# A change to a kernel

A Trainium2 kernel in Tile. Each change is traced through the code before it is run; then its result is given, and at the end why.

## The inputs

From the reference program:

~~~python
D_MODEL = 2048
BATCH = 1
SEQ = 512
DEPTH = 2
DEC_BATCH = 8
DEC_SEQ = 8
PAST_LEN = 4096
PAGE_SIZE = 128
D_MIX = D_MODEL
POOL_WIDTH = D_MIX // 2
POOL_WINDOWS = (2, 4, 8, 16)
POOL_GROUPS = len(POOL_WINDOWS)
POOL_GROUP_DIM = POOL_WIDTH // POOL_GROUPS
POOL_BUF = max(POOL_WINDOWS) - 1
RET_WIDTH = D_MIX - POOL_WIDTH
RET_HEADS = 4
RET_DK = RET_WIDTH // RET_HEADS
RET_DV = RET_WIDTH // RET_HEADS
RET_CHUNK = 128
ROPE_BASE = 10000.0
PLE_DIM = 256
EPS = 1e-6
SPLITS = (POOL_WIDTH, 2 * POOL_WIDTH, 2 * POOL_WIDTH + RET_HEADS * RET_DK,
          2 * POOL_WIDTH + 2 * RET_HEADS * RET_DK, 2 * POOL_WIDTH + 2 * RET_HEADS * RET_DK + RET_WIDTH)
IN_COLS = 2 * POOL_WIDTH + 2 * RET_HEADS * RET_DK + 2 * RET_WIDTH
kernel_name = "hybrid_pool_retention_decoder_step"
_drawn_inputs = setup_inputs
def setup_inputs(seed: int = 0) -> dict:
    key = jax.random.key(seed)
    ks = jax.random.split(key, 20)
    f32 = jnp.float32
    nrm = lambda k, shape, s: jax.random.normal(k, shape, f32) * s
    return {
        "x_prompt": nrm(ks[0], (BATCH, SEQ, D_MODEL), 1.0),
        "x_sample": nrm(ks[1], (DEC_BATCH, DEC_SEQ, D_MODEL), 1.0),
        "state_ret": nrm(ks[2], (DEPTH, DEC_BATCH, RET_HEADS, RET_DK, RET_DV), 0.5),
        "state_pool": nrm(ks[3], (DEPTH, DEC_BATCH, POOL_BUF, POOL_WIDTH), 1.0),
        "p_prompt": nrm(ks[4], (DEPTH, BATCH, SEQ, PLE_DIM), 1.0),
        "p_sample": nrm(ks[5], (DEPTH, DEC_BATCH, DEC_SEQ, PLE_DIM), 1.0),
        "w_in": nrm(ks[6], (DEPTH, D_MODEL, IN_COLS), D_MODEL ** -0.5),
        "w_pool": nrm(ks[7], (DEPTH, POOL_GROUPS, POOL_GROUP_DIM, POOL_GROUP_DIM), POOL_GROUP_DIM ** -0.5),
        "pool_scale": 1.0 + nrm(ks[8], (DEPTH, POOL_WIDTH), 0.02),
        "w_out": nrm(ks[9], (DEPTH, D_MIX, D_MODEL), D_MIX ** -0.5),
        "pre_g": 1.0 + nrm(ks[10], (DEPTH, D_MODEL), 0.02),
        "post_g": 1.0 + nrm(ks[11], (DEPTH, D_MODEL), 0.02),
        "w_ple": nrm(ks[12], (DEPTH, PLE_DIM, D_MODEL), PLE_DIM ** -0.5),
        "ple_g": 1.0 + nrm(ks[13], (DEPTH, D_MODEL), 0.02),
        "w_ple_gate": nrm(ks[14], (DEPTH, D_MODEL, D_MODEL), D_MODEL ** -0.5),
        "b_ple_gate": nrm(ks[15], (DEPTH, D_MODEL), 0.02),
    }
def setup_inputs(seed=0):
    import zlib
    import numpy as np
    out = dict(_drawn_inputs(seed))
    spreads = {}
    factors = {'pool_scale': 12.669, 'post_g': 7.836, 'ple_g': 15.225, 'b_ple_gate': 8.0}
    for name, (base, spread) in spreads.items():
        noise = np.random.default_rng([zlib.crc32(name.encode()), seed]).standard_normal(out[name].shape)
        drawn = base * np.exp(spread * noise) if base else spread * noise
        out[name] = __import__('jax').numpy.asarray(drawn.astype(out[name].dtype))
    for name, factor in factors.items():
        out[name] = (out[name] * factor).astype(out[name].dtype)
    return out
~~~

## The kernel

This version passes the check below. Parts that the changes do not touch are left out, as marked.

~~~python
from contextlib import ExitStack
import concourse.bass as bass
import concourse.tile as tile
from concourse import mybir
from concourse._compat import with_exitstack
F32 = mybir.dt.float32
F32R = mybir.dt.float32r
I32 = mybir.dt.int32
AF = mybir.ActivationFunctionType
ALU = mybir.AluOpType
PSUM = bass.MemoryType.PSUM
P = 128
L = 2
KT = 16
NP = 512
NB = 8
NS = 8
NT = NP + NB * NS
HN = NT // 2
NH = 4
DK = 256
WINDOWS = (2, 4, 8, 16)
BUF = 15
SEG = BUF + NS
EW = BUF + NP + NB * SEG
EPS = 1e-6
HB = 32
def halves(ap):
    return ap.rearrange("p (a b) -> p a b", a=2)
@with_exitstack
def decoder_kernel(ctx: ExitStack, tc: tile.TileContext, a, decay8):
# ... lines 32 to 38 stand in the diff
        return sb.tile(list(shape), dt, tag=f"m{i}", name=f"m{i}", bufs=1)
    class Ring:
        def __init__(self, first, n):
            self.first, self.n, self.i = first, n, 0
        def tile(self, shape=(P, NT), dt=F32):
            t = slot(self.first + self.i, shape, dt)
            self.i = (self.i + 1) % self.n
            return t
    def tmp():
        return buf("tmp")
    def load_const(name, shape):
        t = sb.tile(shape, F32, name="c_" + name)
        nc.sync.dma_start(out=t, in_=a[name])
        return t
    ones = sb.tile([P, P], F32, name="ones")
    nc.vector.memset(ones, 1.0)
    def dram(name, n=KT):
        return [tc.dram_tile([P, NT], F32, name=f"{name}{i}") for i in range(n)]
    x_dram, m_dram = dram("x"), [dram(f"m{l}") for l in range(L)]
    ple_dram = [dram(f"ple{l}") for l in range(L)]
    gate_dram = [dram(f"gate{l}") for l in range(L)]
    proj_dram = [dram(f"proj{l}", 48) for l in range(L)]
    def split(hi, lo, src, scale=None):
        if scale is None:
            nc.scalar.copy(hi, src)
            nc.vector.tensor_tensor(out=lo, in0=src, in1=hi.bitcast(F32), op=ALU.subtract)
        else:
            nc.scalar.activation(hi, src, AF.Copy, scale=scale)
            nc.vector.scalar_tensor_tensor(
                out=lo, in0=src, scalar=scale, in1=hi.bitcast(F32), op0=ALU.mult, op1=ALU.subtract
            )
    def load_weights(src):
        raw = buf("raw", (P, 16, P))
        nc.sync.dma_start(out=raw, in_=src)
        return raw
    def split_part(src):
        hi = buf("wh", (P, 4, P), F32R)
        lo = buf("wl", (P, 4, P), F32R)
        split(hi, lo, src)
        return hi, lo
    def split_weights(raw, first, n):
        parts = [split_part(raw[:, c:c + 4]) for c in range(first, first + n, 4)]
        return [(parts[k // 4][0][:, k % 4], parts[k // 4][1][:, k % 4]) for k in range(n)]
    def mm3(out, wh, wl, xh, xl, start, stop, **kw):
        nc.tensor.matmul(out, wh, xh, start=start, stop=False, **kw)
# ... lines 84 to 94 stand in the diff
                for h in range(2):
                    nc.tensor.matmul(
                        acc[:, h, :HN], u, v[:, h * HN:(h + 1) * HN],
                        start=(i == 0 and passno == 0), stop=(i == n - 1 and passno == 2),
                    )
        return acc[:, :, :HN]
    def operands(xs):
        ops = {n: [] for n in ("b11", "t1", "t2", "t3", "t4", "b21", "b22")}
        for j in range(4):
            x1, x2 = xs(2 * j), xs(2 * j + 1)
            b11, b12 = x1[:, :HN], x1[:, HN:]
            b21, b22 = x2[:, :HN], x2[:, HN:]
            o = slot(j, (P, 2, HN), F32R)
            split(o[:, 0], o[:, 1], b11)
            ops["b11"].append((o[:, 0], o[:, 1]))
            t12 = tmp()
            nc.vector.tensor_tensor(out=t12[:, :HN], in0=b12, in1=b11, op=ALU.subtract)
            nc.vector.tensor_tensor(out=t12[:, HN:], in0=b22, in1=t12[:, :HN], op=ALU.subtract)
            t34 = tmp()
            nc.vector.tensor_tensor(out=t34[:, :HN], in0=b22, in1=b12, op=ALU.subtract)
            nc.vector.tensor_tensor(out=t34[:, HN:], in0=b21, in1=t12[:, HN:], op=ALU.subtract)
            for base, src, n1, n2 in ((4, t12, "t1", "t2"), (12, t34, "t3", "t4"), (20, x2, "b21", "b22")):
                hi, lo = slot(base + 2 * j, (P, NT), F32R), slot(base + 2 * j + 1, (P, NT), F32R)
                split(hi, lo, src)
                ops[n1].append((hi[:, :HN], lo[:, :HN]))
                ops[n2].append((hi[:, HN:], lo[:, HN:]))
        return ops
    def unit(raw, ops, d0, d1, first):
        a11, a12, a21, a22 = (raw[:, 4 * i:4 * i + 4] for i in range(4))
        def combine(x, y, op, eng):
            s = buf("S", (P, 4, P))
            eng.tensor_tensor(out=s, in0=x, in1=y, op=op)
            return s
        def product(out, w, xs, start):
            wh, wl = split_part(w)
            for j, (xh, xl) in enumerate(xs):
                mm3(out, wh[:, j], wl[:, j], xh, xl, start and j == 0, j == 3, skip_group_check=True)
        def put(dst, src):
            if first:
                nc.scalar.copy(dst, src)
            else:
                nc.vector.tensor_tensor(out=dst, in0=dst, in1=src, op=ALU.add)
        def add(dst, src):
            nc.vector.tensor_tensor(out=dst, in0=dst, in1=src, op=ALU.add)
        acc = acc_tile()
        p, q = acc[:, 0, :HN], acc[:, 1, :HN]
        c11, c12, c21, c22 = d0[:, :HN], d0[:, HN:], d1[:, :HN], d1[:, HN:]
# ... lines 142 to 165 stand in the diff
    def rsqrt(out, sums, n):
        v, t = tmp(), tmp()
        nc.vector.tensor_scalar(halves(v), sums, 1.0 / n, EPS, op0=ALU.mult, op1=ALU.add)
        nc.vector.tensor_scalar(out.bitcast(I32), v.bitcast(I32), 1, None, op0=ALU.logical_shift_right)
        nc.vector.tensor_scalar(out.bitcast(I32), out.bitcast(I32), -1.0, float(0x5F3759DF), op0=ALU.mult, op1=ALU.add)
        for _ in range(3):
            nc.vector.scalar_tensor_tensor(out=t, in0=out, scalar=-0.5, in1=out, op0=ALU.mult, op1=ALU.mult)
            nc.vector.tensor_tensor(out=t, in0=t, in1=v, op=ALU.mult)
            nc.vector.scalar_tensor_tensor(out=out, in0=t, scalar=1.5, in1=out, op0=ALU.add, op1=ALU.mult)
    def square_into(acc, src, first):
        if first:
            nc.scalar.activation(acc, src, AF.Square)
        else:
            sq = tmp()
            nc.scalar.activation(sq if src.shape == sq.shape else halves(sq), src, AF.Square)
            nc.gpsimd.tensor_tensor(out=acc, in0=acc, in1=sq, op=ALU.add)
    vec = {n: load_const(n, [P, L, KT]) for n in ("pre_g", "post_g", "ple_g", "b_gate")}
    vec["pool_scale"] = load_const("pool_scale", [P, L, 8])
    consts = {}
# ... lines 185 to 192 stand in the diff
        for b in range(NB):
            bg, r = divmod(b, 4)
            rows = slice(32 * r, 32 * r + 32)
            s0 = s0_ring.tile((P, 2, DK))
            nc.sync.dma_start(out=s0, in_=a["state_ret"][l, b, h].rearrange("(t p) e -> p t e", p=P))
            for dt in range(2):
                nc.tensor.matmul(po_s[rows, bg], qrep[:, dt, b * 32:b * 32 + 32], s0[:, dt], start=(dt == 0), stop=(dt == 1))
            sp = bank((P, 2, DK))
            for dt in range(2):
                nc.tensor.matmul(sp[:, dt], kst[rows, bg, dt * P:(dt + 1) * P], vst[rows, bg], start=True, stop=True)
            nc.vector.scalar_tensor_tensor(out=s0, in0=s0, scalar=decay8[h], in1=sp, op0=ALU.mult, op1=ALU.add)
            nc.sync.dma_start(out=a["new_ret_s"][l, b, h].rearrange("(t p) e -> p t e", p=P), in_=s0)
    pairs = []
    for h in range(NH):
        pairs += [8 + h, 12 + h, 16 + h, 20 + h]
    groups = (3, 2, 1, 0)
    for g in groups:
        pairs += [g, 4 + g]
# ... lines 211 to 217 stand in the diff
            nc.scalar.activation(t, t, AF.Copy, scale=vec["pre_g"][:, l, k:k + 1])
            return t
# ... lines 220 to 226 stand in the diff
                i = 28 + 2 * (k - 8)
                hi, lo = slot(i, (P, NT), F32R), slot(i + 1, (P, NT), F32R)
                split(hi, lo, t, scale=vec["pre_g"][:, l, k:k + 1])
                r2.append((hi, lo))
            rB = buf("long")
            rsqrt(rB, bcast_sum(ss), KT * P)
            cos, sin = buf("long"), buf("long")
            nc.sync.dma_start(out=cos, in_=a["cos"])
            nc.sync.dma_start(out=sin, in_=a["sin"])
            nc.vector.tensor_tensor(out=cos, in0=cos, in1=rB, op=ALU.mult)
# ... lines 237 to 279 stand in the diff
            nc.gpsimd.tensor_tensor(out=x[0], in0=x[0], in1=u[1], op=ALU.subtract)
            nc.gpsimd.tensor_tensor(out=x[1], in0=x[1], in1=u[0], op=ALU.add)
# ... lines 282 to 288 stand in the diff
                yield g
        def split_prompt(x):
            out = []
            for t in x:
                hi, lo = b_ring.tile((P, NP), F32R), b_ring.tile((P, NP), F32R)
                split(hi, lo, t[:, :NP])
                out.append((hi, lo))
            return out
        def by_batch(t):
            return t.rearrange("p d (b t) -> p (d b) t", t=NS)
# ... lines 299 to 305 stand in the diff
            st = buf("u", (P, 2, 256))
            rep = st.rearrange("p d (b r t) -> p (d b) r t", r=4, t=NS)
            top, low = (slice(0, 2), slice(2, 4)) if hi_at == (0, 1) else (slice(0, 4, 2), slice(1, 4, 2))
            both = [P, 16, 2, NS]
            nc.scalar.copy(hi, t)
            hb = by_batch(hi.bitcast(F32)).unsqueeze(2).broadcast_to(both)
            nc.scalar.copy(rep[:, :, top], hb)
            nc.vector.tensor_tensor(out=rep[:, :, low], in0=by_batch(t).unsqueeze(2).broadcast_to(both), in1=hb, op=ALU.subtract)
            tp = bank((P, 2, DK))
            for bg in range(2):
                for dt in range(2):
                    nc.tensor.transpose(tp[:, bg, dt * P:(dt + 1) * P], st[:, dt, bg * P:(bg + 1) * P], consts["ident"])
            out = buf("u", (P, 2, DK), F32R)
            nc.scalar.copy(out, tp)
            return out
        def token_major(x, scale=None):
            out = []
            for j2 in range(2):
                tp = bank((P, 2, DK))
                for j in range(2):
                    for dt in range(2):
                        c = (2 * j2 + j) * P
                        nc.tensor.transpose(tp[:, j, dt * P:(dt + 1) * P], x[dt][:, c:c + P], consts["ident"])
# ... lines 329 to 337 left out
        def head(h):
            ident = consts["ident"]
            mask = buf("mask", (P, 640))
            nc.sync.dma_start(out=mask, in_=a["mask_p"][:, h])
            q = rotary(8 + h)
            qs = split_prompt(q)
            qd = sample_part(q, "qdec_s", h)
            qrep = buf("u", (P, 2, 256))
            nc.scalar.copy(
                qrep.rearrange("p d (b r t) -> p (d b) r t", r=4, t=NS),
                by_batch(qd).unsqueeze(2).broadcast_to([P, 16, 4, NS]),
            )
            k = rotary(12 + h)
            ks = split_prompt(k)
            kst = sample_rows(sample_part(k, "kdec_s", h), (0, 2))
            v = [rot_ring.tile() for _ in range(2)]
            for i, t in enumerate(columns(16 + h)):
                nc.vector.tensor_tensor(out=v[i], in0=t, in1=rB, op=ALU.mult)
            vt = token_major(v)
            vc = buf("smp", (P, 2, 64))
            for e in range(2):
                nc.scalar.copy(vc[:, e], v[e][:, NP:])
            vst = sample_rows(vc, (0, 1))
            tp = bank((P, 512))
            for dt in range(2):
# ... lines 363 to 369 stand in the diff
                sp = bank((P, 512))
                for dt in range(2):
                    mm3(sp[:, :n], ks[dt][0][:, j * P:(j + 1) * P], ks[dt][1][:, j * P:(j + 1) * P],
                        qs[dt][0][:, c0:], qs[dt][1][:, c0:], dt == 0, dt == 1)
                m0 = c0 - j * P + P
                sm = tmp()
                nc.vector.tensor_tensor(out=sm[:, :n], in0=sp[:, :n], in1=mask[:, m0:m0 + n], op=ALU.mult)
                sth, stl = st_ring.tile((P, NP), F32R), st_ring.tile((P, NP), F32R)
                split(sth[:, :n], stl[:, :n], sm[:, :n])
                for e in range(2):
                    mm3(po[:, e, c0:], vt[j][0][:, e * P:(e + 1) * P], vt[j][1][:, e * P:(e + 1) * P],
                        sth[:, :n], stl[:, :n], j == 0, j == 3)
            o = [rot_ring.tile() for _ in range(2)]
            for e in range(2):
                nc.scalar.copy(o[e][:, :NP], po[:, e])
            pss = bank((P, 512))
            for dt in range(2):
                nc.tensor.matmul(pss[:64, :64], k[dt][:, NP:], q[dt][:, NP:], start=(dt == 0), stop=(dt == 1))
            sts = buf("sts", (64, 64))
            nc.vector.tensor_tensor(out=sts, in0=pss[:64, :64], in1=consts["mask_s"][:, h], op=ALU.mult)
            pot = bank((P, 2, 64))
            for e in range(2):
# ... lines 392 to 398 stand in the diff
            pot = bank((P, 2, 2, P))
            for e in range(2):
                for bg in range(2):
                    nc.tensor.transpose(pot[:, e, bg], osb[:, bg, e * P:(e + 1) * P], ident)
            for e in range(2):
                os = o[e][:, NP:].rearrange("p (b t) -> p b t", t=NS)
                new = pot[:, e].rearrange("p g (b r t) -> p (g b) r t", r=4, t=NS)[:, :, 0]
                nc.vector.tensor_tensor(out=os, in0=os, in1=new, op=ALU.add)
            sq, sq2 = tmp(), tmp()
            nc.scalar.activation(sq, o[0], AF.Square)
            nc.scalar.activation(sq2, o[1], AF.Square)
            nc.gpsimd.tensor_tensor(out=sq, in0=sq, in1=sq2, op=ALU.add)
            ro = tmp()
            rsqrt(ro, bcast_sum(sq), DK)
            for e in range(2):
                nc.vector.tensor_tensor(out=o[e], in0=o[e], in1=ro, op=ALU.mult)
            kt = token_major(k, scale=consts["kdec"][:, h])
            sf = bank((P, 2, DK))
            for dt in range(2):
                for j in range(4):
                    mm3(sf[:, dt], kt[j][0][:, dt * P:(dt + 1) * P], kt[j][1][:, dt * P:(dt + 1) * P],
# ... lines 420 to 423 left out
            for i, g in enumerate(silu_gates(20 + h)):
                nc.vector.tensor_tensor(out=o[i], in0=o[i], in1=g, op=ALU.mult)
                nc.sync.dma_start(out=m_dram[l][8 + 2 * h + i], in_=o[i])
        def pool_group(g):
# ... lines 428 to 431 left out
            es = buf("u", (P, 2, NB, SEG))
            nc.sync.dma_start(out=es, in_=a["state_pool"][l, :, 2 * g:2 * g + 2])
            xs = []
            for i, t in enumerate(columns(g)):
                e = buf("d", (P, BUF + NP))
                nc.vector.memset(e[:, :BUF], 0.0)
                nc.vector.tensor_tensor(out=e[:, BUF:], in0=t[:, :NP], in1=rB[:, :NP], op=ALU.mult)
                nc.vector.tensor_tensor(
                    out=es[:, i, :, BUF:], in0=t[:, NP:].rearrange("p (b s) -> p b s", s=NS),
                    in1=rB[:, NP:].rearrange("p (b s) -> p b s", s=NS), op=ALU.mult,
                )
                nc.scalar.copy(npool[:, i, 0], e[:, NP:NP + BUF])
                nc.scalar.copy(npool[:, i, 1:], es[:, i, :, NS:])
                s, ss, sh = e, es[:, i], 1
                while sh < w:
                    n = tmp()[:, :BUF + NP]
                    m = buf("es", (P, NB, SEG))
                    lo = 2 * sh - 1
                    nc.gpsimd.tensor_tensor(out=n[:, lo:], in0=s[:, lo:], in1=s[:, sh - 1:BUF + NP - sh], op=ALU.add)
                    nc.gpsimd.tensor_tensor(out=m[:, :, lo:], in0=ss[:, :, lo:], in1=ss[:, :, sh - 1:SEG - sh], op=ALU.add)
                    s, ss, sh = n, m, 2 * sh
                p = tmp()
                nc.vector.tensor_tensor(out=p[:, :16], in0=s[:, BUF:BUF + 16], in1=consts["invcnt"][:, g], op=ALU.mult)
                nc.vector.tensor_tensor(out=p[:, :16], in0=p[:, :16], in1=e[:, BUF:BUF + 16], op=ALU.subtract)
                nc.vector.scalar_tensor_tensor(
                    out=p[:, 16:NP], in0=s[:, BUF + 16:], scalar=1.0 / w, in1=e[:, BUF + 16:], op0=ALU.mult, op1=ALU.subtract
                )
                nc.vector.scalar_tensor_tensor(
                    out=p[:, NP:].rearrange("p (b s) -> p b s", s=NS), in0=ss[:, :, BUF:], scalar=1.0 / w,
                    in1=es[:, i, :, BUF:], op0=ALU.mult, op1=ALU.subtract,
                )
                hi, lo = buf("u", (P, NT), F32R), buf("u", (P, NT), F32R)
                split(hi, lo, p)
                xs.append((hi, lo))
            nc.sync.dma_start(out=a["new_pool"][l, :, 2 * g:2 * g + 2], in_=npool)
# ... lines 467 to 473 stand in the diff
                    out=halves(y), in0=acc, scalar=vec["pool_scale"][:, l, kt:kt + 1], in1=halves(gate),
                    op0=ALU.mult, op1=ALU.mult,
                )
                nc.sync.dma_start(out=m_dram[l][kt], in_=y)
        for h in range(NH):
            head(h)
        out_ops = operands(mix_loader(l, 8))
        for g in groups:
            pool_group(g)
# ... lines 483 to 516 stand in the diff
            pp.append((hi, lo))
        ssp = buf("long")
        for c8 in range(2):
            raw = load_weights(a["w_ple"][l, :, c8 * 8:(c8 + 1) * 8].rearrange("p c k n -> p (c k) n"))
            w = split_weights(raw, 0, 16)
            for c in range(8):
                ct = c8 * 8 + c
                acc = gemm(w[2 * c:2 * c + 2], pp)
                t = tmp()
                nc.scalar.activation(halves(t), acc, AF.Copy, scale=vec["ple_g"][:, l, ct:ct + 1])
                if ct == 0:
                    nc.scalar.activation(halves(ssp), acc, AF.Square)
                else:
                    square_into(ssp, acc, False)
                nc.sync.dma_start(out=ple_dram[l][ct], in_=t)
        def residual(first):
# ... lines 533 to 539 stand in the diff
                )
                nc.gpsimd.tensor_tensor(out=m, in0=m, in1=xr, op=ALU.add)
                return m
            return xs
# ... lines 544 to 583 stand in the diff
        state = in_first(l, raws)
        ops = in_phase(l, raws, *state)
        out_phase(l, raws, ops)
def _tables(np):
    f = np.float32
    half = DK // 2
    inv = (10000.0 ** (-(np.arange(half, dtype=f) / f(half))).astype(np.float64)).astype(f)
    pos = np.concatenate([np.arange(NP), 4096 + np.tile(np.arange(NS), NB)]).astype(f)
    ang = (inv[:, None] * pos[None, :]).astype(np.float64)
    lg = np.log(f(1.0) - f(2.0) ** (f(-5.0) - np.arange(NH, dtype=f))).astype(np.float64)
    sc = DK ** -0.5
    p = np.arange(P)
    d = (np.arange(640) - P)[None, :] - p[:, None]
    mask = np.where(d[:, None] >= 0, np.exp(np.maximum(d, 0)[:, None] * lg[None, :, None]) * sc, 0.0)
    tok = np.arange(64)
    t, b = tok % NS, tok // NS
    ds = t[None, :] - t[:, None]
    ok = (b[None, :] == b[:, None]) & (ds >= 0)
# ... lines 602 to 609 stand in the diff
        "cos": np.cos(ang), "sin": np.sin(ang), "ident": np.eye(P),
        "kdec": kdec, "qdec_s": qdec_s, "kdec_s": kdec_s,
        "mask_s": mask_s, "mask_p": mask, "invcnt": invcnt,
    }
    return {k: np.ascontiguousarray(v.astype(f)) for k, v in tables.items()}, [float(np.exp(NS * g)) for g in lg]
def kernel(x_prompt, x_sample, state_ret, state_pool, p_prompt, p_sample, w_in, w_pool, pool_scale, w_out,
           pre_g, post_g, w_ple, ple_g, w_ple_gate, b_ple_gate):
    import numpy as np
    import concourse.bacc as bacc
    from concourse.bass_utils import run_bass_kernel_spmd
    def cols(w):
        l, k, c = w.shape
        return np.asarray(w).reshape(l, k // P, P, c // P, P).transpose(0, 3, 2, 1, 4)
    def strassen(w):
        l, k, c = w.shape
        w = np.asarray(w).reshape(l, k // (8 * P), 4, 2, P, c // (2 * P), 2, P)
        return w.transpose(0, 1, 5, 4, 6, 3, 2, 7).reshape(l, k // (8 * P), c // (2 * P), P, 16, P)
    def per_channel(v):
        return np.asarray(v).reshape(L, -1, P).transpose(2, 0, 1)
    arrays, decay8 = _tables(np)
    x = np.concatenate([np.asarray(x_prompt).reshape(NP, -1), np.asarray(x_sample).reshape(NB * NS, -1)])
    p = np.concatenate([np.asarray(p_prompt).reshape(L, NP, -1), np.asarray(p_sample).reshape(L, NB * NS, -1)], axis=1)
    sp = np.asarray(state_pool).reshape(L, NB, BUF, 8, P).transpose(0, 4, 3, 1, 2)
    sp = np.concatenate([sp, np.zeros(sp.shape[:-1] + (NS,), sp.dtype)], axis=-1)
    arrays.update(
        x=x.T.reshape(KT, P, NT).transpose(1, 0, 2),
        p=p.transpose(0, 2, 1).reshape(L, 2, P, NT).transpose(0, 2, 1, 3),
        state_ret=np.asarray(state_ret),
        state_pool=sp.reshape(L, P, 8, NB * SEG),
        w_in1=strassen(w_in)[:, 0],
        w_in2=np.asarray(w_in).reshape(L, 2, 8, P, 24, 2, P)[:, 1].transpose(0, 3, 2, 4, 1, 5).reshape(L, 24, P, 16, P),
        w_out=strassen(w_out)[:, ::-1], w_gate=strassen(w_ple_gate),
        w_ple=cols(w_ple).transpose(0, 2, 1, 3, 4),
        w_pool=np.asarray(w_pool).reshape(L, 4, 2, P, DK).transpose(0, 1, 3, 2, 4),
        pre_g=per_channel(pre_g), post_g=per_channel(post_g), ple_g=per_channel(ple_g),
        b_gate=per_channel(b_ple_gate), pool_scale=per_channel(pool_scale),
    )
    arrays = {k: np.ascontiguousarray(v) for k, v in arrays.items()}
    outs = {
        "y": (P, KT, NT), "new_ret_p": (L, NH, DK, DK), "new_ret_s": (L, NB, NH, DK, DK), "new_pool": (L, P, 8, 9, BUF),
    }
    nc = bacc.Bacc("TRN2", target_bir_lowering=False, num_devices=1, dynamic_dma_scratch_size=1024)
    aps = {k: nc.dram_tensor("in_" + k, v.shape, mybir.dt.from_np(v.dtype), kind="ExternalInput").ap() for k, v in arrays.items()}
    aps.update({k: nc.dram_tensor("out_" + k, s, F32, kind="ExternalOutput").ap() for k, s in outs.items()})
# ... lines 654 to 656 left out
    y = np.asarray(r["out_y"]).transpose(2, 1, 0).reshape(NT, KT * P)
    pool = np.asarray(r["out_new_pool"]).transpose(0, 3, 4, 2, 1).reshape(L, 9, BUF, 8 * P)
    return (
        np.ascontiguousarray(y[:NP]).reshape(1, NP, KT * P),
        np.ascontiguousarray(y[NP:]).reshape(NB, NS, KT * P),
        np.asarray(r["out_new_ret_p"]).reshape(L, 1, NH, DK, DK),
# ... lines 663 to 666 left out
~~~

## The check

Each version is built for the chip and then run in the instruction-level simulator with its race detector on. The run must end, and the outputs must be finite and agree with the reference within bounds. A version can fail by a data race, a semaphore race, a deadlock, NaN or inf, wrong values, a read of memory that it has not written, or a refusal by the build. The simulator fills memory that was never written with NaN and refuses most reads of bytes that still belong to an earlier tile. Tile gives a tile its slot at its first write; tiles of one tag take their slots in the order in which the code first writes them, while other ready work may be reordered; a deadlock over slots is found when the kernel is built.

## Change 1, to the kernel above

~~~diff
--- before.py
+++ after.py
@@ -32,7 +32,7 @@
     nc = tc.nc
     sb = ctx.enter_context(tc.tile_pool(name="sb", bufs=1))
     ps = ctx.enter_context(tc.tile_pool(name="ps", bufs=2, space=PSUM))
-    BUFS = {"raw": 2, "wh": 4, "wl": 4, "S": 3, "long": 5, "tmp": 9, "d": 4, "part": 4, "u": 8, "g": 2, "smp": 2, "es": 2}
+    BUFS = {"raw": 2, "wh": 4, "wl": 4, "S": 4, "long": 5, "tmp": 6, "d": 5, "part": 4, "x": 4, "u": 6, "g": 2, "smp": 2, "es": 2}
     def buf(tag, shape=(P, NT), dt=F32):
         return sb.tile(list(shape), dt, tag=tag, name=tag, bufs=BUFS.get(tag, 1))
     def slot(i, shape=(P, NT), dt=F32):
@@ -84,11 +84,13 @@
         nc.tensor.matmul(out, wh, xl, start=False, stop=False, **kw)
         nc.tensor.matmul(out, wl, xh, start=False, stop=stop, **kw)
     def acc_tile():
-        return ps.tile([P, 2, 512], F32, tag="acc", name="acc", bufs=3)
+        return ps.tile([P, 2, 512], F32, tag="acc", name="acc", bufs=2)
+    def mix_tile():
+        return ps.tile([P, 2, 512], F32, tag="po", name="po", bufs=1)
     def bank(shape):
         return ps.tile(list(shape), F32, tag="pb", name="pb", bufs=2)
-    def gemm(w, xs):
-        acc = acc_tile()
+    def gemm(w, xs, new=acc_tile):
+        acc = new()
         n = len(w)
         for i, ((wh, wl), (xh, xl)) in enumerate(zip(w, xs)):
             for passno, (u, v) in enumerate(((wh, xh), (wh, xl), (wl, xh))):
@@ -142,24 +144,38 @@
         s1 = combine(a21, a22, ALU.add, nc.gpsimd)
         product(p, a11, ops["b11"], True)
         put(c11, p)
+        yield
         product(q, s1, ops["t1"], True)
         s2 = combine(s1, a11, ALU.subtract, nc.vector)
+        s4 = combine(a12, s2, ALU.subtract, nc.vector)
         product(p, s2, ops["t2"], False)
         put(c12, p)
         s3 = combine(a11, a21, ALU.subtract, nc.gpsimd)
+        r = bank((P, HN))
+        product(r, a12, ops["b21"], True)
+        add(c11, r)
         product(p, s3, ops["t3"], False)
         put(c22, p)
         add(c22, q)
+        yield
         product(p, a22, ops["t4"], False)
         put(c21, p)
-        s4 = combine(a12, s2, ALU.subtract, nc.vector)
         product(q, s4, ops["b22"], False)
         add(c12, q)
-        r = bank((P, HN))
-        product(r, a12, ops["b21"], True)
-        add(c11, r)
+    def run_units(units):
+        prev = None
+        for make, done in units:
+            u = make()
+            next(u)
+            if prev:
+                next(prev[0], None)
+                prev[1]()
+            next(u)
+            prev = u, done
+        next(prev[0], None)
+        prev[1]()
     def bcast_sum(src):
-        t = acc_tile()
+        t = mix_tile()
         for h in range(2):
             nc.tensor.matmul(t[:, h, :HN], ones, src[:, h * HN:(h + 1) * HN], start=True, stop=True)
         return t[:, :, :HN]
@@ -185,8 +201,8 @@
     def load_tables():
         consts["ident"] = load_const("ident", [P, P])
         consts["kdec"] = load_const("kdec", [P, NH, 4])
-        consts["qdec_s"] = load_const("qdec_s", [P, NH, 64])
-        consts["kdec_s"] = load_const("kdec_s", [P, NH, 64])
+        consts["qdec_s"] = load_const("qdec_s", [P, NH, NS])
+        consts["kdec_s"] = load_const("kdec_s", [P, NH, NS])
         consts["mask_s"] = load_const("mask_s", [64, NH, 64])
         consts["invcnt"] = load_const("invcnt", [P, 4, 16])
     def retention_state(l, h, s0_ring, qrep, kst, vst, po_s):
@@ -211,7 +227,7 @@
     def in_first(l, raws):
         ss = buf("long") if l == 0 else stats["ss"]
         def xs(k):
-            t = buf("u")
+            t = buf("x")
             nc.sync.dma_start(out=t, in_=a["x"][:, k] if l == 0 else x_dram[k])
             if l == 0:
                 square_into(ss, t, k == 0)
@@ -220,7 +236,7 @@
         def rest():
             r2 = []
             for k in range(8, KT):
-                t = buf("u")
+                t = buf("x")
                 nc.sync.dma_start(out=t, in_=a["x"][:, k] if l == 0 else x_dram[k])
                 if l == 0:
                     square_into(ss, t, False)
@@ -237,43 +253,51 @@
             nc.vector.tensor_tensor(out=sin, in0=sin, in1=rB, op=ALU.mult)
             return r2, rB, cos, sin
         ops = operands(xs)
-        for i, pr in enumerate(pairs):
-            nxt = [("in1", p) for p in pairs[i + 1:]] + [("in2", p) for p in pairs]
-            for kind, p in nxt[:2]:
-                if (kind, p) not in raws:
-                    raws[kind, p] = load_weights(a["w_" + kind][l, p])
-            d0, d1 = buf("d"), buf("d")
-            unit(raws.pop(("in1", pr)), ops, d0, d1, True)
-            nc.sync.dma_start(out=proj_dram[l][2 * pr], in_=d0)
-            nc.sync.dma_start(out=proj_dram[l][2 * pr + 1], in_=d1)
-            if i == 3:
-                if l == 0:
-                    load_tables()
-            if i == 15:
-                out = rest()
-        return out
+        out = []
+        keys = [("in1", p) for p in pairs] + [("in2", p) for p in pairs[:2]]
+        def units():
+            for i, pr in enumerate(pairs):
+                d = buf("d"), buf("d")
+                def make():
+                    fetch(l, raws, keys[i:i + 2])
+                    return unit(raws.pop(("in1", pr)), ops, d[0], d[1], True)
+                def done():
+                    fetch(l, raws, keys[i + 2:i + 3])
+                    for c in range(2):
+                        nc.sync.dma_start(out=proj_dram[l][2 * pr + c], in_=d[c])
+                    if i == 3 and l == 0:
+                        load_tables()
+                    if i == 15:
+                        out.append(rest())
+                yield make, done
+        run_units(units())
+        return out[0]
+    def fetch(l, raws, keys):
+        for key in keys:
+            if key not in raws:
+                src = {"in1": "w_in1", "in2": "w_in2", "out": "w_out", "gate": "w_gate"}[key[0]]
+                ap = a[src][l]
+                for i in key[1:]:
+                    ap = ap[i]
+                raws[key] = load_weights(ap)
     def in_phase(l, raws, r2, rB, cos, sin):
         b_ring, st_ring, rot_ring, s0_ring = Ring(0, 12), Ring(12, 4), Ring(16, 8), Ring(24, 4)
         def columns(pr):
-            i = pairs.index(pr)
-            nxt = [("in2", p) for p in pairs[i + 1:i + 3]]
-            if len(nxt) < 2:
-                nxt += [("out", 0, 0), ("out", 0, 1)][:2 - len(nxt)]
+            keys = [("in2", p) for p in pairs] + [("out", 0, 0), ("out", 0, 1)]
+            i = keys.index(("in2", pr))
             raw = raws.pop(("in2", pr))
             for c in range(2):
                 t = buf("part")
                 nc.sync.dma_start(out=t, in_=proj_dram[l][2 * pr + c])
                 w = split_weights(raw, 8 * c, 8)
                 if c == 1:
-                    for key in nxt:
-                        if key not in raws:
-                            raws[key] = load_weights(a["w_in2"][l, key[1]] if key[0] == "in2" else a["w_out"][l, key[1], key[2]])
+                    fetch(l, raws, keys[i + 1:i + 3])
                 acc = gemm(w, r2)
                 nc.vector.tensor_tensor(out=halves(t), in0=acc, in1=halves(t), op=ALU.add)
                 yield t
         def rotary(pr):
             x = [rot_ring.tile() for _ in range(2)]
-            u = [tmp() for _ in range(2)]
+            u = [buf("d") for _ in range(2)]
             for i, t in enumerate(columns(pr)):
                 nc.vector.tensor_tensor(out=x[i], in0=t, in1=cos, op=ALU.mult)
                 nc.vector.tensor_tensor(out=u[i], in0=t, in1=sin, op=ALU.mult)
@@ -282,7 +306,7 @@
             return x
         def silu_gates(pr):
             for t in columns(pr):
-                g, sg = buf("g"), tmp()
+                g, sg = buf("g"), buf("d")
                 nc.vector.tensor_tensor(out=g, in0=t, in1=rB, op=ALU.mult)
                 nc.scalar.activation(sg, g, AF.Sigmoid)
                 nc.gpsimd.tensor_tensor(out=g, in0=g, in1=sg, op=ALU.mult)
@@ -299,7 +323,10 @@
         def sample_part(x, name, h):
             t = buf("smp", (P, 2, 64))
             for d in range(2):
-                nc.vector.tensor_tensor(out=t[:, d], in0=x[d][:, NP:], in1=consts[name][:, h], op=ALU.mult)
+                nc.vector.tensor_tensor(
+                    out=t[:, d].rearrange("p (b t) -> p b t", t=NS), in0=x[d][:, NP:].rearrange("p (b t) -> p b t", t=NS),
+                    in1=consts[name][:, h].unsqueeze(1).broadcast_to([P, NB, NS]), op=ALU.mult,
+                )
             return t
         def sample_rows(t, hi_at):
             hi = buf("smph", (P, 2, 64), F32R)
@@ -363,7 +390,7 @@
                 nc.tensor.transpose(tp[:64, dt * P:(dt + 1) * P], vc[:, dt], ident)
             vs = buf("vs", (64, DK))
             nc.scalar.copy(vs, tp[:64, :DK])
-            po = acc_tile()
+            po = mix_tile()
             for j in range(4):
                 c0 = min(j, 2) * P
                 n = NP - c0
@@ -392,7 +419,7 @@
                 nc.tensor.matmul(pot[:, e], vs[:, e * P:(e + 1) * P], sts, start=True, stop=True)
             for e in range(2):
                 nc.scalar.copy(o[e][:, NP:], pot[:, e])
-            po_s = acc_tile()[:, 0].rearrange("p (g e) -> p g e", g=2)
+            po_s = mix_tile()[:, 0].rearrange("p (g e) -> p g e", g=2)
             retention_state(l, h, s0_ring, qrep, kst, vst, po_s)
             osb = buf("u", (P, 2, DK))
             nc.scalar.copy(osb, po_s)
@@ -467,7 +494,7 @@
             wh, wl = buf("wh", (P, 2, DK), F32R), buf("wl", (P, 2, DK), F32R)
             split(wh, wl, wraw)
             for c, gate in enumerate(silu_gates(4 + g)):
-                acc = gemm([(wh[:, i, c * P:(c + 1) * P], wl[:, i, c * P:(c + 1) * P]) for i in range(2)], xs)
+                acc = gemm([(wh[:, i, c * P:(c + 1) * P], wl[:, i, c * P:(c + 1) * P]) for i in range(2)], xs, mix_tile)
                 kt = 2 * g + c
                 y = buf("d")
                 nc.vector.scalar_tensor_tensor(
@@ -483,34 +510,39 @@
         return out_ops
     def mix_loader(l, first):
         def xs(k):
-            t = buf("u")
+            t = buf("x")
             nc.sync.dma_start(out=t, in_=m_dram[l][first + k])
             return t
         return xs
-    def out_phase(l, raws, ops):
+    def out_phase(l, raws, ops_out):
         mo = [None] * KT
-        seq = [("out", g, p) for g in range(2) for p in range(8)]
         ssm = buf("long")
-        for n, key in enumerate(seq):
-            _, g, p = key
-            if n == 8:
-                ops = operands(mix_loader(l, 0))
-            for nk in seq[n:n + 2]:
-                if nk not in raws:
-                    raws[nk] = load_weights(a["w_out"][l, nk[1], nk[2]])
-            cts = (2 * p, 2 * p + 1)
-            if g == 0:
-                for ct in cts:
-                    mo[ct] = slot(28 + ct)
-            unit(raws.pop(key), ops, mo[cts[0]], mo[cts[1]], g == 0)
-            if g:
-                for ct in cts:
-                    square_into(ssm, mo[ct], ct == 0)
+        keys = [("out", g, p) for g in range(2) for p in range(8)]
+        ops = {0: ops_out}
+        def out_units():
+            for n, key in enumerate(keys):
+                _, g, p = key
+                cts = (2 * p, 2 * p + 1)
+                def make():
+                    if g not in ops:
+                        ops[g] = operands(mix_loader(l, 0))
+                    fetch(l, raws, keys[n:n + 2])
+                    if g == 0:
+                        for ct in cts:
+                            mo[ct] = slot(28 + ct)
+                    return unit(raws.pop(key), ops[g], mo[cts[0]], mo[cts[1]], g == 0)
+                def done():
+                    fetch(l, raws, keys[n + 2:n + 3])
+                    if g:
+                        for ct in cts:
+                            square_into(ssm, mo[ct], ct == 0)
+                yield make, done
+        run_units(out_units())
         rM = buf("long")
         rsqrt(rM, bcast_sum(ssm), KT * P)
         pp = []
         for k in range(2):
-            t = buf("u")
+            t = buf("x")
             nc.sync.dma_start(out=t, in_=a["p"][l, :, k])
             hi, lo = buf("d", (P, NT), F32R), buf("d", (P, NT), F32R)
             split(hi, lo, t)
@@ -533,7 +565,7 @@
             def xs(k):
                 kt = first + k
                 m = mo[kt]
-                xr = buf("u")
+                xr = buf("x")
                 nc.sync.dma_start(out=xr, in_=a["x"][:, kt] if l == 0 else x_dram[kt])
                 nc.vector.scalar_tensor_tensor(
                     out=m, in0=m, scalar=vec["post_g"][:, l, kt:kt + 1], in1=rM, op0=ALU.mult, op1=ALU.mult
@@ -544,40 +576,52 @@
         if l < L - 1:
             stats["ss"] = buf("long")
         rP = buf("long")
-        seq = [("gate", g, p) for g in range(2) for p in range(8)]
+        keys = [("gate", g, p) for g in range(2) for p in range(8)]
         after = [("in1", p) for p in pairs[:2]] if l < L - 1 else []
-        for n, key in enumerate(seq):
-            _, g, p = key
-            if p == 0:
-                ops = operands(residual(8 * g))
-            for nk in (seq + after)[n:n + 2]:
-                if nk not in raws:
-                    raws[nk] = load_weights(a["w_gate"][l, nk[1], nk[2]] if nk[0] == "gate" else a["w_in1"][l + 1, nk[1]])
-            cts = (2 * p, 2 * p + 1)
-            if g == 0:
-                d = [buf("d") for _ in cts]
-                unit(raws.pop(key), ops, d[0], d[1], True)
-                for ct, t in zip(cts, d):
-                    nc.sync.dma_start(out=gate_dram[l][ct], in_=t)
-                if p == 1:
-                    rsqrt(rP, bcast_sum(ssp), KT * P)
-                continue
-            d = [buf("part") for _ in cts]
-            for ct, t in zip(cts, d):
-                nc.sync.dma_start(out=t, in_=gate_dram[l][ct])
-            unit(raws.pop(key), ops, d[0], d[1], False)
-            for ct, t in zip(cts, d):
-                nc.scalar.activation(t, t, AF.Sigmoid, bias=vec["b_gate"][:, l, ct:ct + 1])
-                pl = buf("u")
-                nc.sync.dma_start(out=pl, in_=ple_dram[l][ct])
-                nc.vector.tensor_tensor(out=pl, in0=pl, in1=rP, op=ALU.mult)
-                nc.vector.tensor_tensor(out=pl, in0=pl, in1=t, op=ALU.mult)
-                nc.gpsimd.tensor_tensor(out=mo[ct], in0=mo[ct], in1=pl, op=ALU.add)
-                if l == L - 1:
-                    nc.sync.dma_start(out=a["y"][:, ct], in_=mo[ct])
-                else:
-                    nc.sync.dma_start(out=x_dram[ct], in_=mo[ct])
-                    square_into(stats["ss"], mo[ct], ct == 0)
+        gate_ops = {}
+        def gate_units():
+            for n, key in enumerate(keys):
+                _, g, p = key
+                cts = (2 * p, 2 * p + 1)
+                d = []
+                def make():
+                    if g not in gate_ops:
+                        gate_ops[g] = operands(residual(8 * g))
+                    fetch(l, raws, keys[n:n + 2])
+                    for ct in cts:
+                        if g == 0:
+                            d.append(buf("d"))
+                        else:
+                            d.append(buf("part"))
+                            nc.sync.dma_start(out=d[-1], in_=gate_dram[l][ct])
+                    return unit(raws.pop(key), gate_ops[g], d[0], d[1], g == 0)
+                def done():
+                    if n + 2 < len(keys):
+                        fetch(l, raws, keys[n + 2:n + 3])
+                    else:
+                        fetch(l + 1, raws, after[n + 2 - len(keys):n + 3 - len(keys)])
+                    if g == 0:
+                        for ct, t in zip(cts, d):
+                            nc.sync.dma_start(out=gate_dram[l][ct], in_=t)
+                        if p == 1:
+                            rsqrt(rP, bcast_sum(ssp), KT * P)
+                    else:
+                        for ct, t in zip(cts, d):
+                            gated(ct, t)
+                yield make, done
+        def gated(ct, t):
+            nc.scalar.activation(t, t, AF.Sigmoid, bias=vec["b_gate"][:, l, ct:ct + 1])
+            pl = buf("x")
+            nc.sync.dma_start(out=pl, in_=ple_dram[l][ct])
+            nc.vector.tensor_tensor(out=pl, in0=pl, in1=rP, op=ALU.mult)
+            nc.vector.tensor_tensor(out=pl, in0=pl, in1=t, op=ALU.mult)
+            nc.gpsimd.tensor_tensor(out=mo[ct], in0=mo[ct], in1=pl, op=ALU.add)
+            if l == L - 1:
+                nc.sync.dma_start(out=a["y"][:, ct], in_=mo[ct])
+            else:
+                nc.sync.dma_start(out=x_dram[ct], in_=mo[ct])
+                square_into(stats["ss"], mo[ct], ct == 0)
+        run_units(gate_units())
     stats = {}
     raws = {("in1", p): load_weights(a["w_in1"][0, p]) for p in pairs[:1]}
     for l in range(L):
@@ -602,8 +646,8 @@
     mask_s = np.where(ok[:, None], np.exp(np.maximum(ds, 0)[:, None] * lg[None, :, None]) * sc, 0.0)
     kdec = np.exp((NP - 1 - (p[:, None, None] + P * np.arange(4)[None, None, :])) * lg[None, :, None]) * sc
     ones = np.ones((P, 1, 1))
-    qdec_s = ones * np.exp((t + 1)[None, :] * lg[:, None])[None]
-    kdec_s = ones * (np.exp((NS - 1 - t)[None, :] * lg[:, None]) * sc)[None]
+    qdec_s = ones * np.exp((t[:NS] + 1)[None, :] * lg[:, None])[None]
+    kdec_s = ones * (np.exp((NS - 1 - t[:NS])[None, :] * lg[:, None]) * sc)[None]
     w = np.array(WINDOWS)
     invcnt = ones * (1.0 / np.minimum(np.arange(16)[None, :] + 1, w[:, None]))[None]
     tables = {
~~~

### Trace

1. Hunks in order.
- BUFS: S 3→4, tmp 9→6, d 4→5, new x 4, u 8→6.
- PSUM: acc 3→2, new tag `po` with one buffer, `gemm` takes `new`.
- `unit` becomes a generator with two yields; the a12 product and `s4` move earlier; `run_units` interleaves units; `bcast_sum` uses `po`.
- Tables `qdec_s`, `kdec_s` shrink from 64 to NS columns.
- `in_first` loads x into `x`; its pair loop becomes `units()` with closures `make` and `done`; `fetch` is new.
- `columns` uses `fetch`; `rotary` and `silu_gates` take `d` instead of `tmp`.
- `sample_part` broadcasts the table; `po` and `po_s` come from `mix_tile`.
- `pool_group` passes `mix_tile`; `out_phase` and the gate phase become generators of closures; `gated` is split out.
- `_tables` builds 8-column tables.

2. PSUM space. Before: acc 3 × 2 banks + pb 2 = 8. After: acc 2 × 2 + po 2 + pb 2 = 8. That is the full set of 8 banks and no more.

3. SBUF space, per partition. One more S tile is 4·128·4 = 2048. Tiles of 2304 bytes: tmp −3, d +1, x +4, u −2, net 0. The tables lose 2·4·56·4 = 1792. Growth is 256 bytes. Visible tags: slots 44·2304 = 101376; raw 16384; wh and wl 16384; S 8192; long 11520; tmp 13824; d 11520; part 9216; x 9216; u 13824; g 4608; smp 1024; es 1472; mask 2560; sts, vs, smph, ones 2304; tables and vectors about 2700. With 1080 for `npool`, if it has that shape, the sum is about 227200. The active size is 229376, and 1024 of scratch leaves 228352. The allocation of `wraw` is in left-out lines; a 2048-byte tag of its own would already have overfilled the passing version on this accounting, so it presumably shares a tag. About 1.1 KiB stays free: no refusal is visible here.

4. `unit` arithmetic. p holds a11·b11, then c11 is copied, then t2 is accumulated with start False, then c12, then t3, then c22, then t4, then c21. q gets s1·t1, is added to c22, then takes s4·b22 and is added to c12. `s4 = a12 - s2` depends only on s2, so moving it is neutral. r is its own bank and is added to c11 after `put(c11, p)`. p and q are separate banks because `acc[:, 0]` and `acc[:, 1]` are 2 KiB each, so neither start clears the other. The algebra is unchanged.

5. `sample_part`: both data views are [P, 8, 8], the table is [P, 8] unsqueezed and broadcast to [P, 8, 8]. The old table repeated with period 8 (`t = tok % NS`), and `t[:NS]` is 0..7. Values match.

6. `run_units` by hand on `units()`. The question is what `done` sees when it is called. `done` reads `i`, `pr` and `d` as free variables of the generator `units()`, with no default arguments, and the generator rebinds them on each trip.
- Trip 0: i=0, pr=pairs[0]=8, d=(A0, A1). `make()` runs at once, so it sees i=0. `next(u)` reaches the first yield, `prev` is None, `next(u)` reaches the second, and `prev = u, done`.
- The `for` statement then resumes the generator: i=1, pr=pairs[1]=12, d=(B0, B1). `make()` creates unit 1 and `next(u)` runs its first part only.
- `next(prev[0], None)` completes unit 0 into A0, A1, because the arguments of `unit` were bound at its call.
- `prev[1]()` calls trip 0's `done`. Its cells now hold i=1, pr=12, d=(B0, B1).

7. What that call issues: `nc.sync.dma_start(out=proj_dram[l][2 * pr + c], in_=d[c])` for c=0,1, so proj_dram[24] from B0 and proj_dram[25] from B1. What is written in them so far? Unit 1 has run `put(c11, p)` and stopped at the yield after it. c11 is `d0[:, :HN]`, so B0 has columns 0..287 and its columns 288..575 are unwritten. B1 holds c21 and c22, both written only after later `next` calls, so B1 has no write at all, hence no slot yet. The DMA reads 576 columns of each. No line between `buf("d")` and this DMA fills them. This is a read of never-written memory, on every schedule: dependency tracking cannot order the read after writes that the program traces later.

8. Middle trip: with i=15 bound, trip 14's `done` issues stores of trip 15's partial tiles and calls `rest()`. Last trip: trip 22's `done` runs with i=23, and the final `prev[1]()` repeats it with i=23, now complete. Each later pair is therefore stored only half built except the last, and pairs[0]=8 is never stored. In `in_phase`, `columns(8)` reads `proj_dram[l][16]` and `[17]`, which nothing wrote. This is a second instance of the same kind.

9. Fetch consequences. Late `done` of trip 0 fetches `keys[3:4]`, while two raw slots hold keys 1 and 2. Key 3 must wait for unit 1's final a22 read. Could that block the stores behind it on the sync queue, which unit 1's writes must wait for? A load without a slot is not ready, and other ready work may be placed before it, so a cycle is not forced by the printed lines. The unwritten operand is there either way.

10. The other phases share the defect. In `out_units`, trip 7's `done` sees g=1, p=0. In `gate_units`, g=0 stores take the next trip's `d`; there `d[1]` is again unwritten after the first part. `gated` would run on tiles of which only c11 has been updated. These come later than step 7.

11. Weighing: the certain fault is the first deferred `done()` in `in_first`, layer 0, which sends B1 to DRAM before any write to it. NaN or wrong values would only follow downstream of that read; a slot deadlock is possible but not forced. The forecast is that the version will fail on a read of unwritten memory.

Verdict before the run: it reads memory that it has not written, or goes out of bounds (chance of passing: 3 in 100).

### Result

The version read memory that it had not written, or went out of bounds.

~~~text
RuntimeError: Attempt to read data for sbuf tensor d_516 (id: 83) accessed memory that's uninitialized
~~~

## Trying a fix

Steps 6, 7 and 10 found this fault; the unwritten SBUF tensor `d_516` in the message belongs to tag `d`, likely step 7's B tiles. Each deferred `done` must keep its own trip's values. Definition-time defaults supply them in all three generators, while `run_units` keeps its overlap.

~~~diff
--- before.py
+++ after.py
@@ -262,5 +262,5 @@
                     fetch(l, raws, keys[i:i + 2])
                     return unit(raws.pop(("in1", pr)), ops, d[0], d[1], True)
-                def done():
+                def done(i=i, pr=pr, d=d):
                     fetch(l, raws, keys[i + 2:i + 3])
                     for c in range(2):
@@ -532,5 +532,5 @@
                             mo[ct] = slot(28 + ct)
                     return unit(raws.pop(key), ops[g], mo[cts[0]], mo[cts[1]], g == 0)
-                def done():
+                def done(n=n, g=g, cts=cts):
                     fetch(l, raws, keys[n + 2:n + 3])
                     if g:
@@ -596,5 +596,5 @@
                             nc.sync.dma_start(out=d[-1], in_=gate_dram[l][ct])
                     return unit(raws.pop(key), gate_ops[g], d[0], d[1], g == 0)
-                def done():
+                def done(n=n, g=g, p=p, cts=cts, d=d):
                     if n + 2 < len(keys):
                         fetch(l, raws, keys[n + 2:n + 3])
~~~

Each `done` now handles the unit just finished, so every stored half is written and `proj_dram[l][16]` is filled. `d` tiles live longer, but two units hold at most four of five; `part` needs four of four. PSUM stays at eight banks. At trip 8 new operands wait for slots that the previous unit still reads, but that unit does not need them. A slot deadlock or a race remains the smaller risk. Chance of passing: 85 in 100.

The patched version passed the check.

The run confirms that binding the loop values at definition ends the refused read, and that build and simulator accept the rest of change 1; the patched version was not run on a chip. The patch cures the fault and gives up neither overlap nor any part of the change. It mends all three generators together, so no run tested the hunks in `out_units` and `gate_units` alone. That `d_516` was one of the B tiles stays likely.

## Why change 1 failed

Python looks up a closure's free names when it is called, not when it is made; a generator that has been resumed has already rebound them. That rule is a matter of the code. On a chip (not run) partly built tiles and stale bytes would go to DRAM, and `proj_dram[l][16]` and `[17]` would be read though never written. Before change 1, plain loops used the results after `unit(...)`, within the same trip.

The trace in hindsight. Steps 6 and 7 decided it, and they hold. Step 8 says that later pairs are stored "half built"; by step 7 only `c11`, a quarter of each pair, is written by then. The SBUF terms of step 3, with its rounded 2700 for tables and vectors, add to 227204 bytes against 228352; its placing of `wraw` rests on left-out lines. The patched version keeps the same tags and passes, which settles for the build and simulator that space suffices. It does not test the doubt of step 9: its fetch after unit 0 is `keys[2:3]`, already requested by the next `make`, so no load of key 3 is traced before those stores. The failing version's message is a refused read in the simulator, so its build had already ended without a slot deadlock. The patch also removes the instances of steps 8 and 10, which no run showed by themselves.

To carry over. When a loop body is turned into closures that are called later, in a generator or in a plain loop, write down the value of every free name at the moment the closure is called, after any rebinding by the loop, and check which parts of those tiles are written by then.
